# Two-layer modulated block: differential attention, paged decode, convolution and pooling branches

A Trainium2 kernel in Tile, and a series of changes to it. Each change is traced through the code, then its result is given.

The kernel runs two layers over 1024 prompt columns and 32 decode columns, held as three blocks of `TB` = 352. Weights stream through `Ring`, which splits each unit of projection weights into a high and a low part, and for the projections `gemm` accumulates three products of such parts in PSUM. Attention and decode run as generators in `side`, stepped between groups of projection matmuls, and take most of their SBUF tiles from the pool `ep` under tags such as `e0` to `e7`, `od` and `ms`. Norms come from `rstd_of`, a table lookup refined by one Newton step whose constant factor is left for a later multiplier. Tracked reads and writes of each tile order the engines, and a tag's slot passes to the next tile only when every access to the previous one is done.

## The inputs

The reference program's inputs, by name, type and shape:

~~~text
x_prompt: float32 [1, 1024, 1024]
x_sample: float32 [8, 4, 1024]
cache_k: float32 [2, 80, 128, 4, 2, 64]
cache_v: float32 [2, 80, 128, 4, 128]
page_table: int32 [8, 8]
state_pool: float32 [2, 8, 15, 512]
state_sconv: float32 [2, 8, 2, 512]
state_cconv: float32 [2, 8, 30, 512]
c_prompt: float32 [1, 1024]
c_sample: float32 [8, 1024]
w_ada: float32 [2, 1024, 3072]
b_ada: float32 [2, 3072]
g_pre: float32 [2, 1024]
g_post: float32 [2, 1024]
w_in: float32 [2, 1024, 10752]
w_pool: float32 [2, 4, 128, 128]
pool_scale: float32 [2, 512]
w_sconv: float32 [2, 3, 512]
w_cconv: float32 [2, 31, 512]
b_cconv: float32 [2, 512]
g_cnorm: float32 [2, 512]
b_cnorm: float32 [2, 512]
lambda_qk: float32 [2, 4, 64]
g_subln: float32 [2, 128]
w_branch: float32 [2, 4, 512, 1024]
w_o: float32 [2, 1024, 1024]
~~~

## The kernel

This version passes the check below. Parts that the changes do not touch are left out, as marked.

~~~python
import math
from collections import deque
from contextlib import ExitStack
import concourse.bass as bass
import concourse.tile as tile
from concourse import mybir
from concourse._compat import with_exitstack
F32 = mybir.dt.float32
F32R = mybir.dt.float32r
BF16 = mybir.dt.bfloat16
I32 = mybir.dt.int32
AF = mybir.ActivationFunctionType
ALU = mybir.AluOpType
AX = mybir.AxisListType
P = 128
D = 1024
SEQ = 1024
DEPTH = 2
NB = 8
NT = 4
NS = NB * NT
T = SEQ + NS
TB = T // 3
NPR = SEQ - 2 * TB
KC = D // P
HD = 64
NH = 4
PAST = 1024
PAGE = 128
NPG = PAST // PAGE
NPOOL = NB * NPG + NB * NPG // 4
EPS = 1e-6
NEG = -1e30
NREG = 48
NORM_POOL = (2, 4)
NWA = 8
LATE = (1, 1)
HALVES = range(4), range(4, 8)
DI = (4, 2)
DY = ((14, 4), (6, 4))
GST = True
NOSYNC = mybir.DependencyInfo(mybir.DependencyClass.NoSync, mybir.DependencyReason.SCHED_ONLY)
O_A, O_B, O_C, O_HB = 0, 512, 1024, 1536
O_VAL, O_GL = 2048, 2560
O_Q, O_K, O_V = 3072, 3584, 4096
O_MG, O_MRG = 4608, 6656
BR_A, BR_B, BR_C, BR_D = 0, 1, 2, 3
MERGE_ORDER = (BR_A, BR_B, BR_D, BR_C)
# ... lines 49 to 65 left out
UNITS = layer_units()
NU = len(UNITS)
assert len(set(UNITS)) == NU == 108
VEC = {}
# ... lines 70 to 74 left out
NVEC = _o
CST = {}
# ... lines 77 to 80 left out
NCST = _o
@with_exitstack
def step_kernel(ctx, tc, xT, wst, wada, kc, vc, ptab, stp, sts, stc, cT, vecs, wpool, lamqk, cst, rope,
# ... lines 84 to 87 left out
    class Pool:
        def __init__(self, name, side=None, bufs=1, **kw):
            self.g = tc.tile_pool(name=name, bufs=bufs, side=side, **kw)
            self.p = self.g.__enter__()
        def __call__(self, tag, *dims, rows=P, bufs=None, dt=F32):
            return self.p.tile([rows, *dims], dt, tag=tag, name=f"{tag}_t", bufs=bufs)
        def close(self):
            self.g.__exit__(None, None, None)
    LEFT, RIGHT = "left", "right"
    def R(ap):
        return ap.bitcast(F32R)
# ... lines 99 to 107 left out
    GG = const("GG", KC, 9)
# ... lines 109 to 112 left out
    pt = const.p.tile([1, NB * NPG], I32, tag="pt", name="pt_t")
# ... lines 114 to 122 left out
    def mm():
        i = psm["i"]
        psm["i"] += 1
        if psm["M"] is not None and i % 5 >= 2:
            return psm["M"]("m2", 512, bufs=3)[:, 0:TB]
        return psA("mm", 512)[:, 0:TB]
    def ms(n=512):
        return psA("ms", 512)[:, 0:n]
    def cv(name, l, i=0, n=1):
        o, _ = VEC[name]
        return vec[:, l, o + i:o + i + n]
    def cc(name, rows=P):
        o, w = CST[name]
        return cs[:rows, o:o + w]
    ident = cc("ident")
    class Ring:
        def __init__(self, pool, nst, nhl):
            self.pool, self.nst, self.nhl = pool, nst, nhl
            self.q, self.fin, self.st, self.hl = [], [], {}, {}
            self.own, self.dest, self.queue = [], {}, sp
            self.nd = self.ns = 0
        def add(self, src):
            self.q.append(src)
            self.fin.append(False)
            return len(self.q) - 1
        def load(self, t):
            self.queue.dma_start(out=t, in_=self.q[self.nd])
            self.st[self.nd] = t
            self.nd += 1
        def pump(self, upto, eng=None, load=True):
            while True:
                while load and self.nd < min(len(self.q), self.ns + self.nst):
                    if isinstance(self.q[self.nd], tuple):
                        self.nd += 1
                    else:
                        self.load(self.pool("wst", 1024, bufs=self.nst))
                i = self.ns
                if i >= self.nd or i > upto:
                    return
                if i not in self.dest:
                    if len(self.own) >= self.nhl and not self.fin[self.own[-self.nhl]]:
                        return
                    self.own.append(i)
                hi, lo = self.dest.get(i) or [self.pool(n, 1024, bufs=self.nhl) for n in ("whi", "wlo")]
                if isinstance(self.q[i], tuple):
                    for t, src in zip((hi, lo), self.q[i]):
                        self.queue.dma_start(out=t, in_=src)
                else:
                    st = self.st.pop(i)
                    sc.activation(out=R(hi), in_=st, func=AF.Copy)
                    (eng or ve).tensor_tensor(out=R(lo), in0=st, in1=hi, op=ALU.subtract)
                self.hl[i] = (hi, lo)
                self.ns += 1
        def get(self, i):
            assert i in self.hl, (i, self.ns, self.nd)
            return self.hl[i]
        def done(self, i, eng=None, ahead=2):
            self.fin[i] = True
            del self.hl[i]
            self.pump(i + ahead, eng)
    NST, NHL = 2, 3
    rmain = Ring(wp, NST, NHL)
    last_mm = [None]
    def pace(inst, on=None):
        on = on or last_mm[0]
        if on is not None:
            tc.add_manual_dep(inst.ins, on.ins.name, NOSYNC, reason="pacing")
    def gemm(out, pairs, first=True, last=True, hook=None, on=None):
        n = len(pairs)
        for i, (lh, rh) in enumerate(pairs):
            last_mm[0] = m = te.matmul(out=out, lhsT=R(lh), rhs=R(rh), start=first and i == 0, stop=last and i == n - 1)
            if on and i == 0:
                pace(m, on)
            if hook and i % 8 == 7 and i < n - 1:
                hook()
    def three(wh, wl, xh, xl, ks, c0, n):
        c = slice(c0, c0 + n)
        return [(w[:, k], x[:, k, c]) for w, x in ((wh, xh), (wl, xh), (wh, xl)) for k in ks]
    side, fill, later, nxt = deque(), deque(), deque(), deque()
    def step_side(n=1):
        for _ in range(n):
            while side:
                try:
                    next(side[0])
                    break
                except StopIteration:
                    side.popleft()
    def skip(n):
        for _ in range(n):
            yield
    def drain_side():
        while side:
            step_side()
    def step_fill(n):
        for _ in range(n):
            if fill:
                fill.popleft()[1]()
    def drain_fill(tag=None):
        while fill and (tag is None or any(t == tag for t, _ in fill)):
            fill.popleft()[1]()
    def after_item():
        while later:
            later.popleft()()
        while nxt:
            later.append(nxt.popleft())
    def flush():
        after_item()
        after_item()
    def ada_prep(ct):
        gp.memset(scs, 0.0)
        c = scs[:, :, 0:9]
        sc.activation(out=c, in_=ct, func=AF.Tanh, scale=0.5)
        ve.scalar_tensor_tensor(out=c, in0=c, scalar=1.0, in1=ct, op0=ALU.add, op1=ALU.mult)
        ve.tensor_scalar(out=c, in0=c, scalar1=0.5, scalar2=None, op0=ALU.mult)
    def ada_mm(acc, k, w):
        c = 32 * (k % 4)
        te.matmul(out=acc[c:c + 32], lhsT=scs[:, k], rhs=w, start=k < 4, stop=k >= 4)
    def ada_unit(ring, idx, kh, acc):
        parts = ring.get(idx)
        for k in range(4):
            ada_mm(acc, 4 * kh + k, parts[k // 2][:, (k % 2) * 512:(k % 2) * 512 + 512])
        ring.done(idx, ahead=3)
    def ada_close(l, n, acc, m18):
        pb = ms().rearrange("p (a b) -> p a b", b=P)
        sc.activation(out=m18, in_=acc, func=AF.Copy)
        for j in range(4):
            tr = te.transpose(out=pb[:, j], in_=m18[:, j * P:(j + 1) * P], identity=ident)
        m = modT[l][:, 4 * n:4 * n + 4]
        b = cv("b_ada", l, 4 * n, 4).unsqueeze(2).to_broadcast([P, 4, 9])
        ve.tensor_reduce(out=m, in_=pb.rearrange("p a (c r) -> p a r c", r=32)[:, :, 0:9], axis=AX.X, op=ALU.add)
        ve.tensor_tensor(out=m, in0=m, in1=b, op=ALU.add)
        return tr
    def make_A(l, k=0, n=KC):
        g = cv("g_pre", l, k, n).unsqueeze(2).to_broadcast([P, n, 9])
        a = Am[:, k:k + n]
        ve.scalar_tensor_tensor(out=a, in0=modT[l][:, 8 + k:8 + k + n], scalar=1.0, in1=g, op0=ALU.add, op1=ALU.mult)
        ve.tensor_scalar(out=a, in0=a, scalar1=-0.5, scalar2=None, op0=ALU.mult)
    def make_G(l):
        g = cv("g_post", l, 0, 8).unsqueeze(2).to_broadcast([P, 8, 9])
        ve.tensor_tensor(out=GG, in0=modT[l][:, 16:24], in1=g, op=ALU.mult)
    def samp(m):
        return m[:, :, 1:9].unsqueeze(2).to_broadcast([P, KC, NT, NB])
    def scols(ap):
        return ap.rearrange("p k (t b) -> p k t b", b=NB)
    def npr(b):
        return TB if b < 2 else NPR
    def two(t):
        return [t[:, 0], t[:, 1]]
    def rstd_of(x, scale, parts, yt, pb=None):
        n = x.shape[-1]
        y, t = yt
        pb = ms(n) if pb is None else pb
        if parts:
            hi, lo = parts
            sc.activation(out=R(hi), in_=x, func=AF.Copy, scale=scale)
            ve.scalar_tensor_tensor(out=R(lo), in0=x, scalar=scale, in1=hi, op0=ALU.mult, op1=ALU.subtract)
            for i in range(2):
                te.matmul(out=pb, lhsT=R(ones), rhs=R(parts[i]), start=i == 0, stop=i == 1)
        else:
            te.matmul(out=pb, lhsT=ones, rhs=x, start=True, stop=True)
            ve.tensor_scalar(out=pb, in0=pb, scalar1=scale, scalar2=None, op0=ALU.mult)
        sc.activation(out=y, in_=pb, func=AF.Abs_reciprocal_sqrt, bias=epsc)
        sc.activation(out=t, in_=y, func=AF.Square)
        ve.scalar_tensor_tensor(out=pb, in0=pb, scalar=EPS, in1=t, op0=ALU.add, op1=ALU.mult)
        ve.scalar_tensor_tensor(out=pb, in0=pb, scalar=-3.0, in1=y, op0=ALU.add, op1=ALU.mult)
        return pb
    def sumsq(x, t, acc):
        for i in range(2):
            k = slice(4 * i, 4 * i + 4)
            o = t[:, k] if t.shape[1] == KC else t
            sc.activation(out=o, in_=x[:, k], func=AF.Square)
            ve.tensor_reduce(out=acc[:, i], in_=o.rearrange("p k n -> p n k"), axis=AX.X, op=ALU.add)
        ve.tensor_tensor(out=acc[:, 0], in0=acc[:, 0], in1=acc[:, 1], op=ALU.add)
        return acc[:, 0]
    def norm_apply(l, b, x, t, rs, hh, hl, pool=(), ks=range(KC)):
        n = npr(b)
        if b == 2:
            ts = t[:, :, n:]
            ve.tensor_tensor(out=ts, in0=x[:, :, n:], in1=rs[:, n:].unsqueeze(1).to_broadcast([P, KC, NS]), op=ALU.mult)
            gp.tensor_tensor(out=scols(ts), in0=scols(ts), in1=samp(Am), op=ALU.mult)
            gp.tensor_tensor(out=scols(ts), in0=scols(ts), in1=samp(modT[l][:, 0:8]), op=ALU.add)
            sc.activation(out=R(hh[:, :, n:]), in_=ts, func=AF.Copy)
            gp.tensor_tensor(out=R(hl[:, :, n:]), in0=ts, in1=hh[:, :, n:], op=ALU.subtract)
        for k in ks:
            shift = modT[l][:, k, 0:1]
            tk, hk = t[:, k, :n], hh[:, k, :n]
            if k in pool:
                gp.tensor_tensor(out=tk, in0=x[:, k, :n], in1=rs[:, :n], op=ALU.mult)
                gp.tensor_scalar(out=tk, in0=tk, scalar1=Am[:, k, 0:1], scalar2=shift, op0=ALU.mult, op1=ALU.add)
                sc.activation(out=R(hk), in_=tk, func=AF.Copy)
                gp.tensor_tensor(out=R(hl[:, k, :n]), in0=tk, in1=hk, op=ALU.subtract)
            else:
                ve.scalar_tensor_tensor(out=tk, in0=x[:, k, :n], scalar=Am[:, k, 0:1], in1=rs[:, :n], op0=ALU.mult, op1=ALU.mult)
                sc.activation(out=R(hk), in_=tk, func=AF.Identity, bias=shift)
                ve.scalar_tensor_tensor(out=R(hl[:, k, :n]), in0=tk, scalar=shift, in1=hk, op0=ALU.add, op1=ALU.subtract)
    def h_tiles():
        return [hpool(f"hh{b}", KC, TB) for b in range(3)], [hpool(f"hl{b}", KC, TB) for b in range(3)]
    pages = {}
    def page(i):
        if i in pages:
            return pages[i]
        r = sp.value_load(pt[0:1, i:i + 1], min_val=0, max_val=NPOOL - 1)
        if len(pages) < NREG:
            pages[i] = r
        return r
    def setup(mk):
        sp.dma_start(out=mk, in_=cst[:, CST["mask"][0]:])
        sp.dma_start(out=vec, in_=vecs)
        sp.dma_start(out=pt, in_=ptab)
        gp.memset(ones, 1.0)
        gp.memset(epsc, EPS)
        ve.tensor_copy(out=R(identr), in_=ident)
        ve.tensor_copy(out=R(maskr), in_=mk)
    def setup_lambda(l, lq):
        lam_init = 0.8 - 0.6 * math.exp(-0.3 * l)
        sp.dma_start(out=lq, in_=lamqk[l].unsqueeze(0).to_broadcast([P, 4, HD]))
        ve.tensor_tensor(out=lq[:, 0:2], in0=lq[:, 0::2], in1=lq[:, 1::2], op=ALU.mult)
        ve.tensor_reduce(out=lamt[:, 0:2], in_=lq[:, 0:2], axis=AX.X, op=ALU.add)
        sc.activation(out=lamt[:, 2:4], in_=lamt[:, 0:2], func=AF.Exp)
        ve.tensor_tensor(out=lamt[:, 0:1], in0=lamt[:, 3:4], in1=lamt[:, 2:3], op=ALU.subtract)
        ve.tensor_scalar(out=nlam[l], in0=lamt[:, 0:1], scalar1=-lam_init, scalar2=None, op0=ALU.add)
        ve.tensor_scalar(out=lamrow[l], in0=cc("map")[:, 1:2], scalar1=nlam[l], scalar2=cc("map")[:, 0:1], op0=ALU.mult,
                         op1=ALU.add)
        for o, name, f, w in ((0, "pool_scale", 0.5, 4), (4, "g_cnorm", 0.5, 4), (8, "b_cnorm", 0.5, 4),
                              (12, "g_subln", -0.25 * (1.0 - lam_init), 1)):
            ve.tensor_scalar(out=hv[:, l, o:o + w], in0=cv(name, l, 0, w), scalar1=f, scalar2=None, op0=ALU.mult)
    ada_q, ada_tail = deque(), deque()
    def layer(l, pos, hh, hl, begun, psB):
        vdone, gdone, kqdone = [False] * NH, [False] * NH, [0] * NH
        def weights(i, n=P):
            return [w.rearrange("p (k n) -> p k n", n=n) for w in rmain.get(i)]
        def drive(units, sides=1, fills=(0,), order=None, begun={}):
            items = order or [(u, b) for u in range(len(units)) for b in range(3)]
            for n, (u, b) in enumerate(items):
                key, ev = units[u]
                i = pos[key]
                wh, wl = weights(i)
                pb, ks = (begun[u, b], HALVES[1]) if (u, b) in begun else (mm(), range(KC))
                gemm(pb, three(wh, wl, hh[b], hl[b], ks, 0, TB), first=(u, b) not in begun, hook=step_side if sides else None)
                ev(b, pb)
                after_item()
# ... lines 364 to 370 left out
        qp_ = Pool(f"qp{l}", LEFT, reuse_waits="tile")
        ep = Pool(f"ep{l}", RIGHT, reuse_waits="tile")
        knew, qsv = ep("knew", NH, NS), ep("qsv", NH, NS)
        vnew, gds = ep("vnew", NH, P, rows=NS), ep("gds", NH, NS)
# ... lines 375 to 412 left out
        def ev_v(h):
            st = {}
            def tr(t0, t1):
                def f():
                    vcm = st["t"]
# ... lines 418 to 429 left out
            def ev(b, pb):
                if b == 0:
                    st["t"] = qp_("vcm", T)
                vcm = st["t"]
                c = slice(b * TB, (b + 1) * TB)
                sc.activation(out=vcm[:, c], in_=pb, func=AF.Copy)
                gp.dma_start(out=v_o[l, h, :, c], in_=vcm[:, c])
                nxt.append(tr((0, 2, 5)[b], (2, 5, 8)[b]))
            return ev
        def ev_gate_d(h):
            def ev(b, pb):
                if b == 0:
                    gdt[h] = gq("gd", T)
                gd = gdt[h]
                th = gq("bth", TB, bufs=2)
                sc.activation(out=th, in_=pb, func=AF.Tanh, scale=0.5)
                ve.scalar_tensor_tensor(out=gd[:, b * TB:(b + 1) * TB], in0=th, scalar=1.0, in1=pb, op0=ALU.add, op1=ALU.mult)
                if b == 2:
                    sc.activation(out=gds[:, h], in_=gd[:, SEQ:], func=AF.Copy)
                    gdone[h] = True
            return ev
        def attn(h):
            E = [[ep(f"e{2 * i + j}", 1024) for j in range(2)] for i in range(2)]
            wt = [ep(f"e{4 + i}", 4, 256) for i in range(4)]
            od, msq = ep("od", 1056), ep("ms", 1024)
            def wtp(lo, k):
                return wt[2 * lo + k // 4][:, k % 4]
            def a_part(qb):
                n = (qb + 1) * P
                q0 = qb * P
                s = sml[:, qb % 4]
                S = [psS(f"s{j}", 1024) for j in range(2)]
                q1 = slice(q0, q0 + P)
                chunks = [(c0, min(512, n - c0)) for c0 in range(0, n, 512)]
                for j in range(2):
                    for c0, w in chunks:
                        c = slice(c0, c0 + max(w, 256))
                        gemm(S[j][:, c], [(qs[j][:, q1], ks[j][:, c])], last=False)
                    gemm(S[j][:, q1], [(identr, maskr)], first=False, last=False)
                    if j == 0:
                        yield
                hi = last_mm[0]
                for c0, w in chunks:
                    c = slice(c0, c0 + max(w, 256))
                    for j in range(2):
                        r = slice(64 * j, 64 * j + 64)
                        gemm(S[j][:, c], [(qs[j][r, q1], kl[r, c])], first=False, on=hi)
                for j in range(2):
                    ve.tensor_reduce(out=s[:, j:j + 1], in_=S[j][:, :n], axis=AX.X, op=ALU.max)
                    ve.tensor_scalar(out=s[:, 2 + j:3 + j], in0=s[:, j:j + 1], scalar1=-0.125, scalar2=None, op0=ALU.mult)
                for j in range(2):
                    sc.activation(out=E[qb % 2][j][:, :n], in_=S[j][:, :n], func=AF.Exp, bias=s[:, 2 + j:3 + j], scale=0.125,
                                  accum_out=s[:, 4 + j:5 + j])
                ve.reciprocal(out=s[:, 6:8], in_=s[:, 4:6])
                ve.tensor_scalar(out=s[:, 7:8], in0=s[:, 7:8], scalar1=nlam[l], scalar2=None, op0=ALU.mult)
                e0, e1 = E[qb % 2][0][:, :n], E[qb % 2][1][:, :n]
                ve.tensor_scalar(out=e0, in0=e0, scalar1=s[:, 6:7], scalar2=None, op0=ALU.mult)
                ve.scalar_tensor_tensor(out=e0, in0=e1, scalar=s[:, 7:8], in1=e0, op0=ALU.mult, op1=ALU.add)
            def t_part(qb):
                e0 = E[qb % 2][0]
                if qb % 2 == 0:
                    for lo in range(2):
                        gp.memset(wtp(lo, qb + 1)[:, 0:P], 0.0)
                c = slice((qb % 2) * P, (qb % 2) * P + P)
                for k0 in range(0, qb + 1, 4):
                    n = min(4, qb + 1 - k0)
                    pb = ms().rearrange("p (a b) -> p a b", b=P)
                    for k in range(n):
                        te.transpose(out=pb[:, k], in_=e0[:, (k0 + k) * P:(k0 + k + 1) * P], identity=ident)
                    hi, lo = wt[k0 // 4][:, :n, c], wt[2 + k0 // 4][:, :n, c]
                    sc.activation(out=R(hi), in_=pb[:, :n], func=AF.Copy)
                    ve.tensor_tensor(out=R(lo), in0=pb[:, :n], in1=hi, op=ALU.subtract)
            def pv(s):
                pb = ms(256)
                pr = []
                for k in range(2 * s + 2):
                    pr += [(vh[:, k], wtp(0, k)), (vh[:, k], wtp(1, k)), (vl[:, k], wtp(0, k))]
                gemm(pb, pr)
                sc.activation(out=od[:, s * 256:s * 256 + 256], in_=pb, func=AF.Copy)
                sc.activation(out=msq[:, s * 256:s * 256 + 256], in_=pb, func=AF.Square)
            for qb in range(10):
                if qb >= 4 and qb % 2 == 0:
                    pv(qb // 2 - 2)
                while qb >= 5 and kqdone[h] < 2 or qb >= 7 and not vdone[h]:
                    yield
                if qb >= 2:
                    t_part(qb - 2)
                    yield
                if qb < 8:
                    yield from a_part(qb)
                    yield
            yield
            pv(3)
            yield
            while not gdone[h]:
                yield
            o = od[:, :SEQ]
            for i in range(2):
                c = slice(i * 512, i * 512 + 512)
                dg, yt = [ep(f"e{i + x}", 1024).rearrange("p (i n) -> p i n", i=2) for x in (0, 2)]
                rs = rstd_of(msq[:, c], 1.0 / P, two(dg), two(yt))
                ve.tensor_tensor(out=o[:, c], in0=o[:, c], in1=rs, op=ALU.mult)
                ve.scalar_tensor_tensor(out=o[:, c], in0=o[:, c], scalar=hv[:, l, 12:13], in1=gdt[h][:, c], op0=ALU.mult, op1=ALU.mult)
            gp.dma_start(out=ysp[2 * l + 1, h, :, 0:SEQ], in_=o)
        def decode(p):
            ring = [ep(f"e{i}", 1024) for i in (0, 1, 2, 3, 4, 5, 7)]
            if p == 0 and GST:
                ring.append(gq("gd", T)[:, 0:1024])
            spare = ep("od", 1056)[:, 0:1024]
            pad = ep("e6", 1024)
            S = psS("s0", 1024)
            tiles = [(kc, [(b + 4 * y, 4 * hf + j) for j in range(4)]) for hf in range(2) for b in range(4) for y in range(2)]
            tiles += [(vc, [(4 * bh + j, pg) for j in range(4)]) for pg in range(NPG) for bh in range(2)]
            bufs = {}
            def load(buf):
                i = len(bufs)
                if i < 32:
                    bufs[i] = buf
                    cache, pages_ = tiles[i]
                    for j, (b, pg) in enumerate(pages_):
                        r = page(b * NPG + pg)
                        sp.dma_start(out=buf[:, j * 256:(j + 1) * 256],
                                     in_=cache[l][bass.ds(r, 1), p].rearrange("a p n -> p (a n)"))
            def again(i):
                if not (bufs[i] is spare and len(bufs) >= 16):
                    load(bufs[i])
            def strided(t, rows, o, dims):
                f = t[rows]
                return bass.AP(tensor=f.tensor, offset=f.offset + o, ap=[f.ap[0], *dims])
            for t in ring + [spare]:
                load(t)
            gp.memset(pad, 0.0)
            for x in range(2):
                for j in range(2):
                    r = slice(64 * j, 64 * j + 64)
                    src = qsv[r, 2 * p + x].rearrange("p (t b) -> p b t", b=NB)
                    sc.activation(out=strided(pad, r, 256 * x + 4 * j, [[32, 8], [1, 4]]), in_=src, func=AF.Copy)
            yield from skip(DI[p])
            for i0 in range(0, 8, 2):
                for i in (i0 + 1, i0):
                    hf, b = divmod(i, 4)
                    for y in (1, 0):
                        w = bufs[2 * i + y].rearrange("p (g x n) -> p x g n", g=4, x=2)
                        for x in range(2):
                            r, c = 64 * x + 32 * y, 256 * x + 32 * (b + 4 * y) - 8 * b
                            te.matmul(out=S[r:r + 32, hf * 512:hf * 512 + 512], lhsT=pad[:, c:c + 32], rhs=w[:, x],
                                      start=b == 1, stop=b == 2)
                for k in range(2 * i0, 2 * i0 + 4):
                    again(k)
                yield from skip(DY[p][0])
            while not all(vdone[:2 * p + 3]):
                yield
            pt_ = ep("od", 1056)
            dsm = ep("ms", 1024)
            wd = dsm[:, 0:512].rearrange("p (g n) -> p g n", g=8)
            tmpd, osb = dsm[:, 512:768], dsm[:, 768:1024]
            Sn = ms(32)
            for x in range(2):
                h = 2 * p + x
                gp.memset(qf, 0.0)
                for j in range(2):
                    r = slice(64 * j, 64 * j + 64)
                    ve.tensor_copy(out=qf[r].rearrange("p (b j t) -> p j b t", b=NB, j=2)[:, j],
                                   in_=qsv[r, h].rearrange("p (t b) -> p b t", b=NB))
                te.matmul(out=Sn[64 * x:64 * x + 64], lhsT=qf, rhs=knew[:, h], start=True, stop=False, skip_group_check=True)
            te.matmul(out=Sn, lhsT=ident, rhs=cc("maskdec"), start=False, stop=True, skip_group_check=True)
            yield
            s = decs
            ve.tensor_reduce(out=s[:, 0:1], in_=S, axis=AX.X, op=ALU.max)
            ve.tensor_reduce(out=s[:, 1:2], in_=Sn, axis=AX.X, op=ALU.max)
            ve.tensor_scalar(out=s[:, 1:2], in0=s[:, 0:1], scalar1=s[:, 1:2], scalar2=-0.125, op0=ALU.max, op1=ALU.mult)
            sc.activation(out=pt_[:, 0:1024], in_=S, func=AF.Exp, bias=s[:, 1:2], scale=0.125, accum_out=s[:, 2:3])
            sc.activation(out=pt_[:, 1024:], in_=Sn, func=AF.Exp, bias=s[:, 1:2], scale=0.125, accum_out=s[:, 3:4])
            ve.tensor_tensor(out=s[:, 4:5], in0=s[:, 2:3], in1=s[:, 3:4], op=ALU.add)
            ve.reciprocal(out=s[:, 4:5], in_=s[:, 4:5])
# ... lines 605 to 610 left out
            for g0 in (0, 4):
                pb = ms()
                for i in range(4):
                    te.transpose(out=pb[:, i * P:(i + 1) * P], in_=pt_[:, (g0 + i) * P:(g0 + i + 1) * P], identity=ident)
                w = pb.rearrange("p (u j q) -> p j u q", j=2, q=NT)
                t = tmpd.rearrange("p (u q) -> p u q", q=NT)
                sc.activation(out=t, in_=w[:, 1], func=AF.Copy)
                ve.tensor_tensor(out=wd[:, g0:g0 + 4].rearrange("p g (u q) -> p (g u) q", q=NT), in0=w[:, 0], in1=t, op=ALU.add)
            pb = ms(P)[:NS]
            te.transpose(out=pb, in_=pt_[:, 1024:1056], identity=ident)
            w = pb.rearrange("p (x a g j q) -> p j x a g q", x=2, a=2, g=4, j=2)
            t = tmpd[:NS, 0:64].rearrange("p (x a g q) -> p x a g q", x=2, a=2, g=4)
# ... lines 623 to 625 left out
                ve.tensor_tensor(out=wv[:, x], in0=w[:, 0, x], in1=t[:, x], op=ALU.add)
            def pads(pg):
                w = pad[:, 256 * (pg % 4):256 * (pg % 4) + 256]
                src = wd[:, pg].rearrange("p (x b q) -> p x b q", x=2, q=NT)
                sc.activation(out=strided(w, slice(0, P), 0, [[4, 2], [32, 8], [1, 4]]), in_=src, func=AF.Copy)
                return w
            load(ep("od", 1056)[:, 0:1024])
            nw = [pads(pg) for pg in range(3)]
            yield
            yield
            O = psS("s0", 1024)[:, 0:256]
            te.matmul(out=O, lhsT=wn[:NS], rhs=vnew[:, 2 * p:2 * p + 2].rearrange("p a b -> p (a b)"), start=True, stop=False)
            for pg in range(NPG):
                w = nw[pg]
                for bh in (1, 0):
                    v = bufs[16 + 2 * pg + bh]
                    for j in range(3, -1, -1):
                        c = 32 * (4 * bh + j) - 8 * bh
                        te.matmul(out=O[32 * j:32 * j + 32], lhsT=w[:, c:c + 32], rhs=v[:, j * 256:(j + 1) * 256],
                                  start=False, stop=bh == 0 and pg == NPG - 1)
                for bh in range(2):
                    load(bufs[16 + 2 * pg + bh])
                if pg + 3 < NPG:
                    nw.append(pads(pg + 3))
                yield from skip(DY[p][1])
            sc.activation(out=osb, in_=O, func=AF.Copy)
            yield
            pb = ms(64)
            for x in range(2):
                te.matmul(out=pb[:, 32 * x:32 * x + 32], lhsT=osb[:, x * P:(x + 1) * P], rhs=cc("sel")[:, 32 * x:32 * x + 32],
# ... lines 656 to 666 left out
        def ub_cols(b):
            return [(slice(2 + b * TB, 2 + b * TB + npr(b)), slice(0, npr(b)))] + \
                ([(slice(1042, 1074), slice(NPR, TB))] if b == 2 else [])
        def ev_bc(c):
            def ev(b, pb):
                if b == 0:
                    bt["u"] = qp_("rop", 4 * TB)[:, :1074]
                    gp.memset(bt["u"][:, 0:2], 0.0)
                    dq.dma_start(out=bt["u"][:, 1026:1042], in_=sts[l, :, c])
                for d_, s_ in ub_cols(b):
                    sc.activation(out=bt["u"][:, d_], in_=pb[:, s_], func=AF.Copy)
            return ev
# ... lines 679 to 700 left out
        def ev_bb(c):
            def ev(b, pb):
                t = bt["t"][:, b * TB:(b + 1) * TB]
                ve.tensor_tensor(out=t, in0=t, in1=pb, op=ALU.mult)
            return ev
        def ev_gate_b(c):
            def ev(b, pb):
                th = gq("bth", TB, bufs=2)
                t = bt["t"][:, b * TB:(b + 1) * TB]
                sc.activation(out=th, in_=pb, func=AF.Tanh, scale=0.5)
                ve.scalar_tensor_tensor(out=th, in0=th, scalar=1.0, in1=pb, op0=ALU.add, op1=ALU.mult)
                ve.scalar_tensor_tensor(out=t, in0=th, scalar=0.5, in1=t, op0=ALU.mult, op1=ALU.mult)
                if b == 2:
                    gp.dma_start(out=ysp[2 * l, c], in_=bt["t"])
            return ev
        def win(o, i, ev):
            return (("in", o + i * P), ev)
# ... lines 718 to 754 left out
        qp_.close()
        cpool = Pool(f"cp{l}", LEFT, bufs=2, reuse_waits="tile")
        gpool = Pool(f"gp{l}", LEFT, reuse_waits="tile")
        sg = gpool("sg", T)
        u_a, ga = gpool("ua", 1191), [gpool(f"ga{i}", T) for i in range(2)]
        s_a = [gpool("sa", 1191), gpool("sb", 1191)]
        def ev_gl(c):
            def ev(b, pb):
                s = sg[:, b * TB:(b + 1) * TB]
                sc.activation(out=s, in_=pb, func=AF.Tanh, scale=0.5)
                gp.tensor_scalar(out=s, in0=s, scalar1=0.5, scalar2=0.5, op0=ALU.mult, op1=ALU.add)
            return ev
# ... lines 767 to 787 left out
            def samples():
                a = st["a"] = cpool("acc", T)
                us = u[:, 1054:1326]
                for i in (0, 16):
                    prd = gpool("prd", 16, 31)
                    v = bass.AP(tensor=us.tensor, offset=us.offset + i, ap=[us.ap[0], [1, 16], [8, 31]])
                    wb = cv("w_cconv", l, c * 31, 31).unsqueeze(1).to_broadcast([P, 16, 31])
                    ve.tensor_tensor(out=prd, in0=v, in1=wb, op=ALU.mult)
                    ve.tensor_reduce(out=a[:, SEQ + i:SEQ + i + 16], in_=prd, axis=AX.X, op=ALU.add)
                ve.tensor_scalar(out=a[:, SEQ:], in0=a[:, SEQ:], scalar1=cv("b_cconv", l, c), scalar2=None, op0=ALU.add)
            def tap(k):
                def f():
                    a, v = st["a"][:, 0:SEQ], u[:, k:k + SEQ]
                    if k == 0:
                        ve.tensor_scalar(out=a, in0=v, scalar1=w(0), scalar2=cv("b_cconv", l, c), op0=ALU.mult, op1=ALU.add)
                    else:
                        pace(ve.scalar_tensor_tensor(out=a, in0=v, scalar=w(k), in1=a, op0=ALU.mult, op1=ALU.add))
                    if k == 30:
                        gp.dma_start(out=csp[l, c], in_=st["a"])
                return f
# ... lines 808 to 810 left out
        FR = (2,)
# ... lines 812 to 826 left out
        def ev_gate_a(c):
            def ev(b, pb):
                g = ga[c % 2][:, b * TB:(b + 1) * TB]
                sc.activation(out=g, in_=pb, func=AF.Tanh, scale=0.5)
                ve.scalar_tensor_tensor(out=g, in0=g, scalar=1.0, in1=pb, op0=ALU.add, op1=ALU.mult)
            return ev
        def ev_a(c):
# ... lines 834 to 846 left out
            return ev
        def pool(c):
            cur, lo = u_a, 0
            for m in range(c + 1):
# ... lines 851 to 894 left out
        def ada_side():
            while ada_tail:
                ada_tail.popleft()()
            if ada_q:
                idx, l_, n, kh = ada_q.popleft()
                if kh == 0:
                    ada_side.acc = psM("ada", 512)
                acc = ada_side.acc
                ada_unit(rmain, idx, kh, acc)
                if kh == 1:
                    ada_tail.append(lambda: ada_close(l_, n, acc, m18))
        def ev_mrg(th):
            def ev(b, pb):
                sc.activation(out=th[:, b * TB:(b + 1) * TB], in_=pb, func=AF.Tanh, scale=0.5)
            return ev
        def reload(c, which):
            r = lnp("rld", T, bufs=2)
            dq.dma_start(out=r, in_=ysp[2 * l + which, c])
            sc.activation(out=R(yh[:, c]), in_=r, func=AF.Copy)
            ve.tensor_tensor(out=R(yl[:, c]), in0=r, in1=yh[:, c], op=ALU.subtract)
# ... lines 915 to 942 left out
            def ev(b, pb):
                if b == 0:
                    st["x"] = lnp("rld", T, bufs=2)
                    dq.dma_start(out=st["x"], in_=csp[l, c])
                cl = slice(b * TB, (b + 1) * TB)
                th = lnp("ls1", TB) if b % 2 else lnp("ls2", TB)
                x = st["x"][:, cl]
                sc.activation(out=th, in_=pb, func=AF.Tanh, scale=0.5)
                ve.scalar_tensor_tensor(out=th, in0=th, scalar=1.0, in1=pb, op0=ALU.add, op1=ALU.mult)
                ve.scalar_tensor_tensor(out=x, in0=th, scalar=0.25, in1=x, op0=ALU.mult, op1=ALU.mult)
                sc.activation(out=R(yh[:, c, cl]), in_=x, func=AF.Copy)
                ve.tensor_tensor(out=R(yl[:, c, cl]), in0=x, in1=yh[:, c, cl], op=ALU.subtract)
            return ev
        split = []
        def split_merged(d):
            if not split:
                split.extend(h_tiles())
            for b in range(3):
                mh, ml = split[0][b][:, d], split[1][b][:, d]
                m = mg[:, d, b * TB:(b + 1) * TB]
                sc.activation(out=R(mh), in_=m, func=AF.Copy, scale=0.5)
                ve.scalar_tensor_tensor(out=R(ml), in0=m, scalar=0.5, in1=mh, op0=ALU.mult, op1=ALU.subtract)
# ... lines 965 to 1022 left out
        for b in range(3):
# ... lines 1024 to 1043 left out
            for d in range(0, KC, 2):
                o_, x_ = ob[:, d:d + 2], xb[:, d:d + 2]
                ve.scalar_tensor_tensor(out=o_, in0=rs.unsqueeze(1).to_broadcast([P, 2, TB]), scalar=-0.5, in1=o_,
                                        op0=ALU.mult, op1=ALU.mult)
                (gp if d % 4 else ve).tensor_tensor(out=x_, in0=x_, in1=o_, op=ALU.add)
            if not last:
                gp.dma_start(out=xmid[b], in_=xb)
                rs = rstd_of(sumsq(xb, ob, op("acc", 2, TB)), 1.0 / D, two(op("parts", 2, TB)), two(op("yt", 2, TB)))
                for t, x in zip(nh, "hl"):
                    t.append(hpool(f"h{x}{b}", KC, TB))
                norm_apply(l + 1, b, xb, ob, rs, nh[0][b], nh[1][b])
            else:
                for d in range(0, KC, 4):
                    sp.dma_start(out=y_o[b][:, d:d + 4], in_=xb[:, d:d + 4])
        wop.close()
        op.close()
        psM.close()
        psm["M"] = None
        return nh
    with tc.manual_schedule(engines={mybir.EngineType.SP}):
        hpool = Pool("h", LEFT, reuse_waits="tile")
        h = h_tiles()
        sx = Pool("sx", RIGHT, reuse_waits="tile")
        xb0, accs = [sx(f"x{b}", KC, TB) for b in range(3)], [sx(f"acc{b}", 2, TB) for b in range(3)]
        tx = sx("tx", 4, TB)
        su = Pool("su", RIGHT, reuse_waits="tile")
        wa, m18 = {}, su("m18", 512)
        ct = su("ct", KC, 9)
        sp.dma_start(out=ct, in_=cT)
        def ada_load(n):
            for kq in range(4):
                wa[n, kq] = su("wa", 2, 512, bufs=NWA)
                sp.dma_start(out=wa[n, kq], in_=wada[0, n, kq])
        def ada_first(n, acc):
            for k in range(KC):
                ada_mm(acc, k, wa[n, k // 2][:, k % 2])
            return ada_close(0, n, acc, m18)
        def rstd_x(b):
            a = accs[b]
            pb = rstd_of(a[:, 0], 1.0 / D, None, (a[:, 1], tx[:, 0]))
            sc.activation(out=a[:, 0], in_=pb, func=AF.Copy)
        for b in range(2):
            sp.dma_start(out=xb0[b], in_=xT[b])
        sp.dma_start(out=cs, in_=cst[:, :CST["mask"][0]])
        ada_load(0)
        setup(su("mk", P))
        ada_load(2)
        ada_prep(ct)
        pos = []
        adas = [(0, n, kh) for n in (4, 5) for kh in range(2)] + [(1, n, kh) for n in range(6) for kh in range(2)]
        for l in range(DEPTH):
            po = {}
            for i_, u in enumerate(UNITS[:NU - KC]):
                po[u] = rmain.add(wst[l, i_])
                if l == 0 and u[0] == "in" and u[1] >= O_MRG and u[1] // P % 2:
                    l_, n, kh = adas.pop(0)
                    ada_q.append((rmain.add((wada[l_, n, 2 * kh], wada[l_, n, 2 * kh + 1])), l_, n, kh))
            for d in range(KC):
                po[("wo", d)] = rmain.add(wst[l, NU - KC + d])
            pos.append(po)
        for b in range(2):
            sumsq(xb0[b], tx, accs[b])
        ada_first(0, psA("mm", 512))
        rstd_x(0)
        rstd_x(1)
        for i in range(NHL):
            rmain.load(su(f"w{i}", 1024))
        ada_first(2, psA("mm", 512))
        make_A(0, 0, 4)
        rmain.pump(NHL - 1, load=False)
        sp.dma_start(out=xb0[2], in_=xT[2])
        ada_load(1)
        ada_load(3)
        psB, begun = Pool("psB", bufs=4, space=bass.MemoryType.PSUM), {}
        sb = [p_(t, 512)[:, 0:TB] for p_, t, n in ((psB, "b", 4), (psA, "mm", 2)) for _ in range(n)]
        for n in (1, 3):
            tr = ada_first(n, ms())
        make_A(0, 4, 4)
        for b in range(2):
            if b:
                sumsq(xb0[2], tx, accs[2])
                rstd_x(2)
            norm_apply(0, b, xb0[b], xb0[b], accs[b][:, 0], h[0][b], h[1][b], NORM_POOL, HALVES[0])
            for u in range(3):
                pb = begun[u, b] = sb.pop(0)
                wh, wl = [w.rearrange("p (k n) -> p k n", n=P) for w in rmain.get(u)]
                gemm(pb, three(wh, wl, h[0][b], h[1][b], HALVES[0], 0, TB), last=False, on=tr if (b, u) >= LATE else None)
        su.close()
        for b in range(3):
            norm_apply(0, b, xb0[b], xb0[b], accs[b][:, 0], h[0][b], h[1][b], NORM_POOL, HALVES[1] if b < 2 else range(KC))
        sx.close()
        for l in range(DEPTH):
            h = layer(l, pos[l], *h, begun, psB)
            begun, psB = {}, None
        psA.close()
        hpool.close()
# ... lines 1140 to 1142 left out
_OUT_SHAPES = [
# ... lines 1144 to 1147 left out
def _consts():
    import numpy as np
    c = np.zeros((P, NCST), np.float32)
    def put(name, a):
        o, w = CST[name]
        c[:a.shape[0], o:o + w] = a
# ... lines 1154 to 1166 left out
    put("ptab", np.tile(np.array(pt, np.float32).reshape(1, 60), (P, 1)))
# ... lines 1168 to 1172 left out
    rope = np.stack([np.tile(cos, (4, 1)), np.concatenate([-sin, sin, -sin, sin], 0)])
# ... lines 1174 to 1228 left out
_INS = ["xT", "wst", "wada", "kc", "vc", "ptab", "stp", "sts", "stc", "cT", "vecs", "wpool", "lamqk", "cst", "rope"]
def kernel(**inputs):
# ... lines 1231 to 1238 left out
    for name in _INS:
        a = _np.ascontiguousarray(laid[name])
        arrays[f"in_{name}_dram"] = a
        args.append(nc.dram_tensor(f"in_{name}_dram", a.shape, _mybir.dt.from_np(a.dtype), kind="ExternalInput").ap())
    for i, shape in enumerate(_OUT_SHAPES):
        args.append(nc.dram_tensor(f"out_{i}_dram", shape, F32, kind="ExternalOutput").ap())
# ... lines 1245 to 1249 left out
~~~

## The check

Each version is built for the chip and then run in the instruction-level simulator with its race detector on. The run must end, and the outputs must be finite and agree with the reference within bounds. A version can fail by a data race (a PSUM bank conflict among them), a semaphore race, a deadlock, NaN or inf, wrong values, a read of memory that it has not written, or a refusal by the build. The simulator fills memory that was never written with NaN and refuses most reads of bytes that still belong to an earlier tile. Tile gives a tile its slot at its first write; tiles of one tag take their slots in the order in which the code first writes them, while other ready work may be reordered; a deadlock over slots is found when the kernel is built.

## Change 1, to the kernel above

~~~diff
--- before.py
+++ after.py
@@ -32,9 +32,7 @@
 EPS = 1e-6
 NEG = -1e30
 NREG = 48
-NORM_POOL = (2, 4)
 NWA = 8
-LATE = (1, 1)
 HALVES = range(4), range(4, 8)
 DI = (4, 2)
 DY = ((14, 4), (6, 4))
@@ -294,7 +292,7 @@
             ve.tensor_reduce(out=acc[:, i], in_=o.rearrange("p k n -> p n k"), axis=AX.X, op=ALU.add)
         ve.tensor_tensor(out=acc[:, 0], in0=acc[:, 0], in1=acc[:, 1], op=ALU.add)
         return acc[:, 0]
-    def norm_apply(l, b, x, t, rs, hh, hl, pool=(), ks=range(KC)):
+    def norm_apply(l, b, x, t, rs, hh, hl, ks=range(KC)):
         n = npr(b)
         if b == 2:
             ts = t[:, :, n:]
@@ -306,15 +304,9 @@
         for k in ks:
             shift = modT[l][:, k, 0:1]
             tk, hk = t[:, k, :n], hh[:, k, :n]
-            if k in pool:
-                gp.tensor_tensor(out=tk, in0=x[:, k, :n], in1=rs[:, :n], op=ALU.mult)
-                gp.tensor_scalar(out=tk, in0=tk, scalar1=Am[:, k, 0:1], scalar2=shift, op0=ALU.mult, op1=ALU.add)
-                sc.activation(out=R(hk), in_=tk, func=AF.Copy)
-                gp.tensor_tensor(out=R(hl[:, k, :n]), in0=tk, in1=hk, op=ALU.subtract)
-            else:
-                ve.scalar_tensor_tensor(out=tk, in0=x[:, k, :n], scalar=Am[:, k, 0:1], in1=rs[:, :n], op0=ALU.mult, op1=ALU.mult)
-                sc.activation(out=R(hk), in_=tk, func=AF.Identity, bias=shift)
-                ve.scalar_tensor_tensor(out=R(hl[:, k, :n]), in0=tk, scalar=shift, in1=hk, op0=ALU.add, op1=ALU.subtract)
+            ve.scalar_tensor_tensor(out=tk, in0=x[:, k, :n], scalar=Am[:, k, 0:1], in1=rs[:, :n], op0=ALU.mult, op1=ALU.mult)
+            sc.activation(out=R(hk), in_=tk, func=AF.Identity, bias=shift)
+            ve.scalar_tensor_tensor(out=R(hl[:, k, :n]), in0=tk, scalar=shift, in1=hk, op0=ALU.add, op1=ALU.subtract)
     def h_tiles():
         return [hpool(f"hh{b}", KC, TB) for b in range(3)], [hpool(f"hl{b}", KC, TB) for b in range(3)]
     pages = {}
@@ -527,7 +519,9 @@
             for i in range(2):
                 c = slice(i * 512, i * 512 + 512)
                 dg, yt = [ep(f"e{i + x}", 1024).rearrange("p (i n) -> p i n", i=2) for x in (0, 2)]
-                rs = rstd_of(msq[:, c], 1.0 / P, two(dg), two(yt))
+                msq = ep(f"e{4 + i}", 1024)[:, 0:512]
+                sc.activation(out=msq, in_=o[:, c], func=AF.Square)
+                rs = rstd_of(msq, 1.0 / P, two(dg), two(yt))
                 ve.tensor_tensor(out=o[:, c], in0=o[:, c], in1=rs, op=ALU.mult)
                 ve.scalar_tensor_tensor(out=o[:, c], in0=o[:, c], scalar=hv[:, l, 12:13], in1=gdt[h][:, c], op0=ALU.mult, op1=ALU.mult)
             gp.dma_start(out=ysp[2 * l + 1, h, :, 0:SEQ], in_=o)
@@ -1065,7 +1059,6 @@
         h = h_tiles()
         sx = Pool("sx", RIGHT, reuse_waits="tile")
         xb0, accs = [sx(f"x{b}", KC, TB) for b in range(3)], [sx(f"acc{b}", 2, TB) for b in range(3)]
-        tx = sx("tx", 4, TB)
         su = Pool("su", RIGHT, reuse_waits="tile")
         wa, m18 = {}, su("m18", 512)
         ct = su("ct", KC, 9)
@@ -1079,11 +1072,18 @@
                 ada_mm(acc, k, wa[n, k // 2][:, k % 2])
             return ada_close(0, n, acc, m18)
         def rstd_x(b):
-            a = accs[b]
-            pb = rstd_of(a[:, 0], 1.0 / D, None, (a[:, 1], tx[:, 0]))
-            sc.activation(out=a[:, 0], in_=pb, func=AF.Copy)
-        for b in range(2):
-            sp.dma_start(out=xb0[b], in_=xT[b])
+            t, y = two(accs[b])
+            pb = ms(TB)
+            for i in range(2):
+                tx = su("tx", 4, TB, bufs=2)
+                sc.activation(out=tx, in_=xb0[b][:, 4 * i:4 * i + 4], func=AF.Square)
+                for k in range(4):
+                    te.matmul(out=pb, lhsT=ones, rhs=tx[:, k], start=i + k == 0, stop=i + k == 4)
+            sc.activation(out=y, in_=pb, func=AF.Abs_reciprocal_sqrt, bias=epsc, scale=1.0 / D)
+            sc.activation(out=t, in_=y, func=AF.Square, scale=1.0 / 32)
+            ve.scalar_tensor_tensor(out=pb, in0=pb, scalar=EPS * D, in1=t, op0=ALU.add, op1=ALU.mult)
+            ve.scalar_tensor_tensor(out=t, in0=pb, scalar=-3.0, in1=y, op0=ALU.add, op1=ALU.mult)
+        sp.dma_start(out=xb0[0], in_=xT[0])
         sp.dma_start(out=cs, in_=cst[:, :CST["mask"][0]])
         ada_load(0)
         setup(su("mk", P))
@@ -1101,36 +1101,35 @@
             for d in range(KC):
                 po[("wo", d)] = rmain.add(wst[l, NU - KC + d])
             pos.append(po)
-        for b in range(2):
-            sumsq(xb0[b], tx, accs[b])
+        rstd_x(0)
         ada_first(0, psA("mm", 512))
-        rstd_x(0)
-        rstd_x(1)
         for i in range(NHL):
             rmain.load(su(f"w{i}", 1024))
+        sp.dma_start(out=xb0[1], in_=xT[1])
         ada_first(2, psA("mm", 512))
         make_A(0, 0, 4)
         rmain.pump(NHL - 1, load=False)
-        sp.dma_start(out=xb0[2], in_=xT[2])
         ada_load(1)
         ada_load(3)
+        sp.dma_start(out=xb0[2], in_=xT[2])
         psB, begun = Pool("psB", bufs=4, space=bass.MemoryType.PSUM), {}
         sb = [p_(t, 512)[:, 0:TB] for p_, t, n in ((psB, "b", 4), (psA, "mm", 2)) for _ in range(n)]
-        for n in (1, 3):
-            tr = ada_first(n, ms())
-        make_A(0, 4, 4)
-        for b in range(2):
-            if b:
-                sumsq(xb0[2], tx, accs[2])
-                rstd_x(2)
-            norm_apply(0, b, xb0[b], xb0[b], accs[b][:, 0], h[0][b], h[1][b], NORM_POOL, HALVES[0])
+        def first_half(b):
+            norm_apply(0, b, xb0[b], xb0[b], accs[b][:, 0], h[0][b], h[1][b], HALVES[0])
             for u in range(3):
                 pb = begun[u, b] = sb.pop(0)
                 wh, wl = [w.rearrange("p (k n) -> p k n", n=P) for w in rmain.get(u)]
-                gemm(pb, three(wh, wl, h[0][b], h[1][b], HALVES[0], 0, TB), last=False, on=tr if (b, u) >= LATE else None)
+                gemm(pb, three(wh, wl, h[0][b], h[1][b], HALVES[0], 0, TB), last=False)
+        first_half(0)
+        rstd_x(1)
+        first_half(1)
+        for n in (1, 3):
+            ada_first(n, ms())
+        make_A(0, 4, 4)
+        rstd_x(2)
         su.close()
         for b in range(3):
-            norm_apply(0, b, xb0[b], xb0[b], accs[b][:, 0], h[0][b], h[1][b], NORM_POOL, HALVES[1] if b < 2 else range(KC))
+            norm_apply(0, b, xb0[b], xb0[b], accs[b][:, 0], h[0][b], h[1][b], HALVES[1] if b < 2 else range(KC))
         sx.close()
         for l in range(DEPTH):
             h = layer(l, pos[l], *h, begun, psB)
~~~

The change drops the GPSIMD path of `norm_apply`, sums the first layer's squares by matmul in `rstd_x`, reorders the start-up, and squares `o` afresh in `attn`. Two things are to be checked: whether `rstd_x` leaves the same quantity in `accs[b]` from `xb0[b]` not yet overwritten by `norm_apply`, and whether the new `msq` takes slots `e4` and `e5` only after `pv(3)` has read `wt`.

In `rstd_x` the flag `start=i + k == 0` is true at the first of eight products only, and `stop=i + k == 4` at `i` = 1, `k` = 3 only, so `pb` holds the sum S of 1024 squares. `y` is the reciprocal root of S/D + `EPS`, and `scale=1.0 / 32` makes `t` equal to `y` squared over 1024. Then (S + `EPS * D`) times `t` is (S/D + `EPS`) times `y` squared. Adding -3.0 and multiplying by `y` puts -2 times the reciprocal root in `accs[b][:, 0]`, which is what the old `rstd_x` copied there from `rstd_of`. The calls run `rstd_x(0)`, `first_half(0)`, `rstd_x(1)`, `first_half(1)`, `rstd_x(2)`, then the last loop, so each block is squared before its in-place overwrite.

`ep` has one slot per tag, and `e4`, `e5` hold `wt[0]`, `wt[1]`, last read in `pv(3)`. The Square that first writes the new `msq` stands after `pv(3)` and waits for that release. Each round squares its own 512 columns of `o` before scaling them.

Verdict: it passes the check.

Result: the version passed the check.

## Change 2, on top of change 1

~~~diff
--- before.py
+++ after.py
@@ -443,7 +443,9 @@
         def attn(h):
             E = [[ep(f"e{2 * i + j}", 1024) for j in range(2)] for i in range(2)]
             wt = [ep(f"e{4 + i}", 4, 256) for i in range(4)]
-            od, msq = ep("od", 1056), ep("ms", 1024)
+            od = ep("od", 1056)
+            qz = ep("ms", 1056)[:, 0:512].rearrange("p (i j q) -> p i j q", i=2, j=2)
+            gp.memset(qz, 0.0)
             def wtp(lo, k):
                 return wt[2 * lo + k // 4][:, k % 4]
             def a_part(qb):
@@ -452,20 +454,18 @@
                 s = sml[:, qb % 4]
                 S = [psS(f"s{j}", 1024) for j in range(2)]
                 q1 = slice(q0, q0 + P)
-                chunks = [(c0, min(512, n - c0)) for c0 in range(0, n, 512)]
+                chunks = [slice(c0, min(c0 + 512, n)) for c0 in range(0, n, 512)]
                 for j in range(2):
-                    for c0, w in chunks:
-                        c = slice(c0, c0 + max(w, 256))
+                    r = slice(64 * j, 64 * j + 64)
+                    sc.activation(out=R(qz[r, qb % 2, j]), in_=qs[j][r, q1], func=AF.Copy)
+                for j in range(2):
+                    for c in chunks:
                         gemm(S[j][:, c], [(qs[j][:, q1], ks[j][:, c])], last=False)
-                    gemm(S[j][:, q1], [(identr, maskr)], first=False, last=False)
+                        if c is chunks[-1]:
+                            gemm(S[j][:, q1], [(identr, maskr)], first=False, last=False)
+                        gemm(S[j][:, c], [(qz[:, qb % 2, j], kl[:, c])], first=False)
                     if j == 0:
                         yield
-                hi = last_mm[0]
-                for c0, w in chunks:
-                    c = slice(c0, c0 + max(w, 256))
-                    for j in range(2):
-                        r = slice(64 * j, 64 * j + 64)
-                        gemm(S[j][:, c], [(qs[j][r, q1], kl[r, c])], first=False, on=hi)
                 for j in range(2):
                     ve.tensor_reduce(out=s[:, j:j + 1], in_=S[j][:, :n], axis=AX.X, op=ALU.max)
                     ve.tensor_scalar(out=s[:, 2 + j:3 + j], in0=s[:, j:j + 1], scalar1=-0.125, scalar2=None, op0=ALU.mult)
@@ -479,9 +479,6 @@
                 ve.scalar_tensor_tensor(out=e0, in0=e1, scalar=s[:, 7:8], in1=e0, op0=ALU.mult, op1=ALU.add)
             def t_part(qb):
                 e0 = E[qb % 2][0]
-                if qb % 2 == 0:
-                    for lo in range(2):
-                        gp.memset(wtp(lo, qb + 1)[:, 0:P], 0.0)
                 c = slice((qb % 2) * P, (qb % 2) * P + P)
                 for k0 in range(0, qb + 1, 4):
                     n = min(4, qb + 1 - k0)
@@ -493,12 +490,12 @@
                     ve.tensor_tensor(out=R(lo), in0=pb[:, :n], in1=hi, op=ALU.subtract)
             def pv(s):
                 pb = ms(256)
-                pr = []
-                for k in range(2 * s + 2):
-                    pr += [(vh[:, k], wtp(0, k)), (vh[:, k], wtp(1, k)), (vl[:, k], wtp(0, k))]
-                gemm(pb, pr)
+                pr = [(v, lo, k) for k in range(2 * s + 2) for v, lo in ((vh, 0), (vh, 1), (vl, 0))]
+                pr = pr[:-4] + pr[-3:] + pr[-4:-3]
+                for i, (v, lo, k) in enumerate(pr):
+                    c = slice(P if k == 2 * s + 1 else 0, 256)
+                    gemm(pb[:, c], [(v[:, k], wtp(lo, k)[:, c])], first=i == 0, last=i == len(pr) - 1)
                 sc.activation(out=od[:, s * 256:s * 256 + 256], in_=pb, func=AF.Copy)
-                sc.activation(out=msq[:, s * 256:s * 256 + 256], in_=pb, func=AF.Square)
             for qb in range(10):
                 if qb >= 4 and qb % 2 == 0:
                     pv(qb // 2 - 2)
@@ -573,8 +570,8 @@
                 yield from skip(DY[p][0])
             while not all(vdone[:2 * p + 3]):
                 yield
-            pt_ = ep("od", 1056)
-            dsm = ep("ms", 1024)
+            pt_ = ep("ms", 1056)
+            dsm = ep("od", 1056)
             wd = dsm[:, 0:512].rearrange("p (g n) -> p g n", g=8)
             tmpd, osb = dsm[:, 512:768], dsm[:, 768:1024]
             Sn = ms(32)
@@ -623,7 +620,7 @@
                 src = wd[:, pg].rearrange("p (x b q) -> p x b q", x=2, q=NT)
                 sc.activation(out=strided(w, slice(0, P), 0, [[4, 2], [32, 8], [1, 4]]), in_=src, func=AF.Copy)
                 return w
-            load(ep("od", 1056)[:, 0:1024])
+            load(ep("ms", 1056)[:, 0:1024])
             nw = [pads(pg) for pg in range(3)]
             yield
             yield
~~~

The low key product now uses a zero-padded query `qz`, `pv` narrows the last key block's columns instead of zeroing weights, and `decode` swaps tags `od` and `ms`. Two things are to be checked: whether `qz[:, qb % 2, j]` is zero outside head half `j` at every use, and whether each column of `pb` in `pv` is started once and sums exactly the written columns of `wtp`.

`gp.memset(qz, 0.0)` clears all 512 columns, two `qb` parities by two head halves by 128. The only later writer is `sc.activation(out=R(qz[r, qb % 2, j]), in_=qs[j][r, q1], func=AF.Copy)`, with `r` the 64 rows of half `j`. Plane `j` thus keeps zeros in the other 64 rows for every `qb`. Against `kl[:, c]`, all of whose rows the version it starts from already read, those rows add nothing. Each chunk of `S[j]` lies in one 512-column bank and is started once, by its first product; the mask and the low product follow with `first=False`.

In `pv`, `pr[:-4] + pr[-3:] + pr[-4:-3]` puts the three products of block `2 * s + 1` before the last product of block `2 * s`. Item 0 has `k` = 0, which is never `2 * s + 1`, so the one start covers all 256 columns, and the last item is full width too. `t_part(2 * s)` writes columns 0 to 127 for `k` up to `2 * s`; `t_part(2 * s + 1)` writes 128 to 255 up to `2 * s + 1`. The narrowed `c` takes just those: 6s + 3 and 6s + 6 products. In `decode`, the score loop reads `spare` for the last time before `dsm` is first written in slot `od`, and the transposes read `pt_` before the next load takes slot `ms`, so each slot is released by earlier work.

Verdict: it passes the check.

Result: the version passed the check.

## Change 3, on top of change 2

~~~diff
--- before.py
+++ after.py
@@ -32,7 +32,9 @@
 EPS = 1e-6
 NEG = -1e30
 NREG = 48
+NORM_POOL = (2, 4)
 NWA = 8
+LATE = (1, 1)
 HALVES = range(4), range(4, 8)
 DI = (4, 2)
 DY = ((14, 4), (6, 4))
@@ -252,9 +254,7 @@
         return tr
     def make_A(l, k=0, n=KC):
         g = cv("g_pre", l, k, n).unsqueeze(2).to_broadcast([P, n, 9])
-        a = Am[:, k:k + n]
-        ve.scalar_tensor_tensor(out=a, in0=modT[l][:, 8 + k:8 + k + n], scalar=1.0, in1=g, op0=ALU.add, op1=ALU.mult)
-        ve.tensor_scalar(out=a, in0=a, scalar1=-0.5, scalar2=None, op0=ALU.mult)
+        ve.scalar_tensor_tensor(out=Am[:, k:k + n], in0=modT[l][:, 8 + k:8 + k + n], scalar=1.0, in1=g, op0=ALU.add, op1=ALU.mult)
     def make_G(l):
         g = cv("g_post", l, 0, 8).unsqueeze(2).to_broadcast([P, 8, 9])
         ve.tensor_tensor(out=GG, in0=modT[l][:, 16:24], in1=g, op=ALU.mult)
~~~

The change restores the constants `NORM_POOL` and `LATE` and removes from `make_A` the multiplication of `Am` by -0.5. Two things are to be checked: whether the restored constants leave the calls of `norm_apply` and `gemm` as they were, and whether `Am` times the `rs` that `rstd_x` and `rstd_of` produce gives the normalised input with the right sign and scale.

`norm_apply` in the version it starts from has the parameters `l, b, x, t, rs, hh, hl, ks`, with no `pool`, and `first_half` calls `gemm` with `last=False` and no `on`. `NORM_POOL` and `LATE` are module names that these calls do not take, so both calls stay as they were.

`rstd_x` ends with `ve.scalar_tensor_tensor(out=t, in0=pb, scalar=-3.0, in1=y, op0=ALU.add, op1=ALU.mult)`. There `pb` is (mean square + `EPS`) times `y` squared, close to 1, so `accs[b][:, 0]` holds (1 - 3) times the reciprocal root, that is -2 times. `rstd_of` closes with the same -3.0 step and returns -2 times as well. `norm_apply` forms `tk` as `x` times `Am[:, k, 0:1]` times `rs`, then adds `shift`; its sample columns take the same two factors. `make_A` now leaves (1 + scale) times `g_pre` in `Am`, with no constant. The product is -2 times the modulated input, while `shift` keeps its own sign and size. The input projections of both layers read these wrong `hh` and `hl`.

Verdict: it gives wrong values.

Result: the version gave wrong values.

~~~text
output 0 (1, 1024, 1024): relative error 1.027e+00 (under 2e-2 is asked for); farthest at (0, 910, 923): -9.363679885864258 for 5.124957084655762
output 1 (8, 4, 1024): relative error 1.060e+00 (under 2e-2 is asked for); farthest at (7, 1, 961): -7.639246463775635 for 4.570066452026367
output 2 (2, 1, 1024, 4, 2, 64): relative error 2.776e+00 (under 2e-2 is asked for); farthest at (0, 0, 657, 0, 1, 22): -10.8209810256958 for 4.420702934265137
output 3 (2, 1, 1024, 4, 128): relative error 2.786e+00 (under 2e-2 is asked for); farthest at (0, 0, 745, 3, 124): 10.152268409729004 for -4.686725616455078
output 4 (2, 1, 15, 512): relative error 2.800e+00 (under 2e-2 is asked for); farthest at (1, 0, 10, 302): -8.534050941467285 for 4.469761371612549
[cut]
~~~

## Change 4, on top of change 2

~~~diff
--- before.py
+++ after.py
@@ -490,11 +490,10 @@
                     ve.tensor_tensor(out=R(lo), in0=pb[:, :n], in1=hi, op=ALU.subtract)
             def pv(s):
                 pb = ms(256)
-                pr = [(v, lo, k) for k in range(2 * s + 2) for v, lo in ((vh, 0), (vh, 1), (vl, 0))]
-                pr = pr[:-4] + pr[-3:] + pr[-4:-3]
-                for i, (v, lo, k) in enumerate(pr):
-                    c = slice(P if k == 2 * s + 1 else 0, 256)
-                    gemm(pb[:, c], [(v[:, k], wtp(lo, k)[:, c])], first=i == 0, last=i == len(pr) - 1)
+                for k in (*range(2 * s), 2 * s + 1, 2 * s):
+                    c = slice(128 * (k % 2) if k == 2 * s + 1 else 0, 256)
+                    gemm(pb[:, c], [(v[:, k], wtp(lo, k)[:, c]) for v, lo in ((vh, 0), (vh, 1), (vl, 0))],
+                         first=k == 0, last=k == 2 * s)
                 sc.activation(out=od[:, s * 256:s * 256 + 256], in_=pb, func=AF.Copy)
             for qb in range(10):
                 if qb >= 4 and qb % 2 == 0:
~~~

The flat list of products in `pv` becomes a loop over key blocks that takes block `2 * s + 1` before block `2 * s`, with `first` and `last` set by `k`. Two things are to be checked: whether the narrowed `c` keeps unwritten columns of `wtp` out of every matmul, and whether for every `s` the group with `first` true precedes all other writes to `pb`.

`c` starts at `128 * (k % 2)` when `k == 2 * s + 1`, which is odd, so that block uses columns 128 to 255, the ones `t_part(2 * s + 1)` writes. Every other block has both halves written by the two `t_part` calls of the pair. No unwritten column of `wtp` is read.

The loop runs over `(*range(2 * s), 2 * s + 1, 2 * s)` with `first=k == 0`. For `s` of 1 to 3 it begins at block 0, full width and started. For `s` = 0, `range(0)` is empty and the order is 1, 0. Block 1 comes first with `first=False`, so its three matmuls carry no start, on a fresh `ms` tile that nothing has written. By the Trainium skill's "PSUM — Partial Sum Buffer", a matmul without that flag adds wherever an earlier matmul left the written bit. The first of them reads bytes of an earlier `ms` tile, and the simulator refuses it.

A second fault follows: block 0 then starts all 256 columns and overwrites block 1's products, so a chip would lose them. The refused read comes earlier.

Verdict: it reads memory that it has not written, or goes out of bounds.

Result: the version read memory that it had not written, or went out of bounds.

~~~text
RuntimeError: Attempt to read data for psum tensor ms_t_1327 (id: 35) accessed memory that's potentially conflicting with
  - ms_t_816 (line 91, id: 30)
~~~
